# A change to a kernel

A Trainium2 kernel in raw Bass. Each change is traced through the code before it is run; then its result is given, and at the end why.

## The inputs

From the reference program:

~~~python
D_MODEL = 1024
BATCH = 1
SEQ = 256
DEPTH = 2
EXPAND = 2
MIX_W = EXPAND * D_MODEL
A_W = MIX_W // 2
B_W = MIX_W - A_W
POOL_WINDOWS = (2, 4, 8, 16)
POOL_GROUPS = len(POOL_WINDOWS)
POOL_CH = A_W // POOL_GROUPS
CONV_K = 31
IN0_W = A_W + 2 * B_W + MIX_W
HEAD_DIM = 64
N_HEADS = D_MODEL // HEAD_DIM
ATT_W = N_HEADS * HEAD_DIM
IN1_W = 4 * ATT_W
MOBA_BLOCK = 256
MOBA_TOPK = 3
Q_CHUNK = 32
N_EVEN = (DEPTH + 1) // 2
N_ODD = DEPTH // 2
EPS = 1e-6
kernel_name = "hybrid_pool_conformer_moba_block"
_drawn_inputs = setup_inputs
def setup_inputs(seed: int = 0) -> dict:
    key = jax.random.key(seed)
    ks = jax.random.split(key, 20)
    f32 = jnp.float32
    nrm = lambda k, shape, scale: jax.random.normal(k, shape, f32) * scale
    return {
        "x": nrm(ks[0], (BATCH, SEQ, D_MODEL), 1.0),
        "norm0_g": 1.0 + nrm(ks[1], (N_EVEN, D_MODEL), 0.05),
        "w_in0": nrm(ks[2], (N_EVEN, D_MODEL, IN0_W), D_MODEL ** -0.5),
        "pool_w": nrm(ks[3], (N_EVEN, POOL_GROUPS, POOL_CH, POOL_CH), POOL_CH ** -0.5),
        "pool_scale": 1.0 + nrm(ks[4], (N_EVEN, A_W), 0.1),
        "conv_w": nrm(ks[5], (N_EVEN, CONV_K, B_W), CONV_K ** -0.5),
        "conv_b": nrm(ks[6], (N_EVEN, B_W), 0.02),
        "cnorm_g": 1.0 + nrm(ks[7], (N_EVEN, B_W), 0.05),
        "cnorm_b": nrm(ks[8], (N_EVEN, B_W), 0.02),
        "w_out0": nrm(ks[9], (N_EVEN, MIX_W, D_MODEL), 0.5 * MIX_W ** -0.5),
        "norm1_g": 1.0 + nrm(ks[10], (N_ODD, D_MODEL), 0.05),
        "w_in1": nrm(ks[11], (N_ODD, D_MODEL, IN1_W), D_MODEL ** -0.5),
        "q_norm_g": 1.0 + nrm(ks[12], (N_ODD, HEAD_DIM), 0.05),
        "k_norm_g": 1.0 + nrm(ks[13], (N_ODD, HEAD_DIM), 0.05),
        "w_out1": nrm(ks[14], (N_ODD, ATT_W, D_MODEL), 0.5 * ATT_W ** -0.5),
    }
def setup_inputs(seed=0):
    import zlib
    import numpy as np
    out = dict(_drawn_inputs(seed))
    spreads = {}
    factors = {'norm0_g': 3.293,
     'pool_scale': 3.115,
     'conv_b': 8.0,
     'cnorm_g': 7.703,
     'cnorm_b': 8.0,
     'norm1_g': 6.1,
     'q_norm_g': 8.0,
     'k_norm_g': 8.0}
    for name, (base, spread) in spreads.items():
        noise = np.random.default_rng([zlib.crc32(name.encode()), seed]).standard_normal(out[name].shape)
        drawn = base * np.exp(spread * noise) if base else spread * noise
        out[name] = __import__('jax').numpy.asarray(drawn.astype(out[name].dtype))
    for name, factor in factors.items():
        out[name] = (out[name] * factor).astype(out[name].dtype)
    return out
~~~

## The kernel

This version passes the check below. Parts that the changes do not touch are left out, as marked.

~~~python
from contextlib import ExitStack
import concourse.bass as bass
from concourse import mybir
F32 = mybir.dt.float32
F32R = mybir.dt.float32r
ALU = mybir.AluOpType
ACT = mybir.ActivationFunctionType
AX_X = mybir.AxisListType.X
P = 128
S = 256
D = 1024
KD = D // P
TT = S // P
HEADS, DH = 16, 64
TAPS = 31
PAD = TAPS - 1
EPS = 1e-6
UNIT = 2048
UC = UNIT // KD
WINDOWS = (2, 4, 8, 16)
APAD = 16
FAR = 1.0e30
BG = [2 * i for i in range(4)]
BV = [2 * i + 1 for i in range(4)]
# ... lines 25 to 29 left out
OB = [25 + i for i in range(4)]
Z1 = [29 + i for i in range(4)]
KU = [33, 39]
QU = [35, 41]
VU = [37, 43]
# ... lines 35 to 42 stand in the diff
GQ, GK = 48, 49
CW = 50
NV = CW + KD * TAPS
IC = 0
DIST = IC + 4 * 15
# ... lines 48 to 50 left out
def cut_index(n):
    return sum(1 for m in range(n) if m not in NATIVE)
CUTS = [n for n in range(NU) if n not in NATIVE]
# ... lines 54 to 59 left out
def cut_slot(n):
    return cut_index(n) % 3 if n < Z1[0] else (n - Z1[0]) % 4
def released(n):
    return n + 1 if n < PAIRS[0] or n >= O1[0] else PAIRS[(n - PAIRS[0]) // 2] + 2
def slot_free(n):
    if n == Z1[3]:
        return released(OB[3])
    before = [m for m in CUTS if m < n and cut_slot(m) == cut_slot(n)]
    return released(before[-1]) if before else None
# ... lines 69 to 74 stand in the diff
def head_steps(octet):
    gap, to_turn, to_values, first = (4, 7, 10, 3) if octet == 0 else (3, 6, 9, 13)
    scores = [gap * i + first + octet * VAL_STEP for i in range(8)]
    return scores, [s + to_turn for s in scores], [s + to_values for s in scores]
# ... lines 79 to 87 left out
def conv_order():
    first = [(g, k) for g in (0, 2) for k in range(1, TAPS)]
    second = [(g, k) for g in (1, 3) for k in range(1, TAPS)]
    order = first[:LEAD]
    for i in range(len(second)):
        order += [second[i]] + first[LEAD + i:LEAD + i + 1]
    return order
def conv_plan():
    plan, last, used, count, rest = {}, {}, [], 0, conv_order()
    for n in range(BV[1], OA[0] + 1):
        plan[n] = []
        budget = LONG_SLOT if n in (A[2] + 1, ZB[0] + 1) else SLOT
        while rest and (budget > 0 or n == OA[0]):
# ... lines 101 to 106 left out
            if len(tiles) == 2 and k in PRODUCT_TAPS and pair < (n - 1) // 2 and A[0] - 3 <= n <= LAST_PRODUCT:
                count += 1
                plan[n].append((tiles, k, len(used), max(last.get(c, 0) for c in tiles), count))
# ... lines 110 to 112 left out
            else:
                for c in tiles:
                    count += 1
                    plan[n].append(((c,), k, None, last.get(c, 0), count))
# ... lines 117 to 122 left out
EARLY = (BG[0], BV[0]), (Z1[0], Z1[1])
def hybrid_trunk(nc, xT, w, vec, const, out):
    with ExitStack() as ctx:
        def sb(name, shape, dt=F32):
            return ctx.enter_context(nc.sbuf_tensor(name, shape, dt))
        def sem(name):
            return ctx.enter_context(nc.semaphore(name))
        raw = sb("raw", [P, RAW, UNIT])
        w_hi = sb("w_hi", [P, CUT, UNIT], F32R)
        w_lo = sb("w_lo", [P, CUT, UNIT], F32R)
        yb_hi, yb_lo = [w[:, CUT - 1, :].rearrange("p (c t) -> p c t", c=KD) for w in (w_hi, w_lo)]
        X = sb("X", [P, KD, S])
# ... lines 135 to 140 stand in the diff
        taps_lo = sb("taps_lo", [P, TAPS], F32R)
        u_hi = sb("u_hi", [P, PAD + S], F32R)
        u_lo = sb("u_lo", [P, PAD + S], F32R)
        root = sb("root", [P, S])
# ... lines 145 to 156 left out
        def part(n):
            nonlocal at
# ... lines 159 to 164 left out
        YP = part(KD * S).rearrange("p (c t) -> p c t", c=KD)
# ... lines 166 to 172 left out
        SQ = YP
# ... lines 174 to 186 left out
        si = part(2 * 8).rearrange("p (b c) -> p b c", b=2)
        nmax = part(2 * 2).rearrange("p (b c) -> p b c", b=2)
        den = part(2 * 2).rearrange("p (b c) -> p b c", b=2)
        rden = part(2 * 2).rearrange("p (b c) -> p b c", b=2)
# ... lines 191 to 197 stand in the diff
        hi_cut, lo_cut = sem("hi_cut"), sem("lo_cut")
        unit_done = sem("unit_done")
        sq_ready, folded = sem("sq_ready"), sem("folded")
        rms_sum = sem("rms_sum")
        root_ready, rinv_ready = sem("root_ready"), sem("rinv_ready")
        h_ready, hhi_ready, hlo_ready = sem("h_ready"), sem("hhi_ready"), sem("hlo_ready")
        late = sem("late")
        taps_cut, uhi_ready, ulo_ready = sem("taps_cut"), sem("uhi_ready"), sem("ulo_ready")
        diag_ready, conv_done, conv_out = sem("diag_ready"), sem("conv_done"), sem("conv_out")
        sig_ready, u_ready = sem("sig_ready"), sem("u_ready")
        a_ready, win, pooled, phi_ready, plo_ready = (
            sem("a_ready"), sem("win"), sem("pooled"), sem("phi_ready"), sem("plo_ready"))
        sz_ready, yp_ready = sem("sz_ready"), sem("yp_ready")
        ya_ready, yahi_ready, yalo_ready = sem("ya_ready"), sem("yahi_ready"), sem("yalo_ready")
        first_tap, product_ready, tap = sem("first_tap"), sem("product_ready"), sem("tap")
        mean_sum, centred, normed, swished = sem("mean_sum"), sem("centred"), sem("normed"), sem("swished")
        yb_ready, ybhi_ready, yblo_ready = sem("yb_ready"), sem("ybhi_ready"), sem("yblo_ready")
        bank_closed, x_updated = sem("bank_closed"), sem("x_updated")
        sz1_ready = sem("sz1_ready")
        qk_sq, qk_ss, qk_sr, qk_si, qk_normed = (
            sem("qk_sq"), sem("qk_ss"), sem("qk_sr"), sem("qk_si"), sem("qk_normed"))
        qk_turned, qk_out, v_out = sem("qk_turned"), sem("qk_out"), sem("v_out")
        scored, neg_ready, exped, rden_ready, prob_ready = (
            sem("scored"), sem("neg_ready"), sem("exped"), sem("rden_ready"), sem("prob_ready"))
        p_turned, p_out, pv_done, oz_ready, ozhi_ready, ozlo_ready = (
            sem("p_turned"), sem("p_out"), sem("pv_done"), sem("oz_ready"), sem("ozhi_ready"), sem("ozlo_ready"))
        block = ctx.enter_context(nc.Block())
        def diagonals(k):
            pair = (ya_hi, ya_lo) if k < CONV_CUT else (yb_hi, yb_lo)
            c, a = (k % CONV_CUT) // 2, P * (k % 2)
            return [t[:, c, a:a + P] for t in pair]
        def column(c, n=1):
            return V_[:, c:c + n]
        def halves(t, slot, half):
# ... lines 232 to 240 stand in the diff
                        sp.wait_ge(unit_done, m + 1)
                    else:
                        sp.wait_ge(lo_cut, 2 * cut_index(m) + 2)
# ... lines 244 to 253 stand in the diff
            nc.gpsimd.memset(eps[:, :], EPS).then_inc(ones_set, 1)
            nc.gpsimd.memset(mhalf[:, :], -0.5).then_inc(pads_set, 1)
            nc.gpsimd.memset(U[:, :, 0:PAD], 0.0).then_inc(pads_set, 1)
            nc.gpsimd.memset(AP[:, :, 0:APAD], 0.0).then_inc(pads_set, 1)
            pool.wait_ge(vec_in, 16)
            pool.wait_ge(const_in, 16)
            nc.gpsimd.tensor_tensor(qscale[:, :], C_[:, QSC:QSC + KD], column(GQ).to_broadcast([P, KD]),
                                    ALU.mult).then_inc(qs_set, 1)
            pool.wait_ge(pads_set, 3)
            for r in range(8):
                pool.wait_ge(qk_ss, r + 1)
                nc.gpsimd.tensor_scalar(sr[:, r % 2, :], ss[:, r % 2, :], EPS, None, ALU.add).then_inc(qk_sr, 1)
# ... lines 266 to 268 left out
        def _(act):
            def cut_hi(n):
                if n >= NU or n in NATIVE:
                    return
                act.wait_ge(raw_in[n % RAW], 16 * (n // RAW + 1))
                if slot_free(n):
                    act.wait_ge(unit_done, slot_free(n))
                for half in range(2):
                    nc.scalar.copy(halves(w_hi, cut_slot(n), half), halves(raw, n % RAW, half)).then_inc(hi_cut, 1)
            def square(group, m, source):
                nc.scalar.activation(SQ[:, 2 * m:2 * m + 2, :], source[:, 2 * m:2 * m + 2, :], ACT.Square).then_inc(sq_ready, 1)
# ... lines 280 to 283 left out
            def prime(func):
                nonlocal primings
                nc.scalar.activation(primed[:, primings:primings + 1], eps[:, :], func)
                primings += 1
            def high_h(step, m):
                act.wait_ge(h_ready, 4 * step + m + 1)
                to = h_hi if step % 2 else ya_hi
                nc.scalar.copy(to[:, 2 * m:2 * m + 2, :], H[:, 2 * m:2 * m + 2, :]).then_inc(hhi_ready, 1)
            def late_gate(layer, i, dst, func, done):
                act.wait_ge(late, 2 * layer + i + 1)
                nc.scalar.activation(dst, dst, func).then_inc(done, 1)
            act.dma_start(V_[:, :], vec).then_inc(vec_in, 16)
# ... lines 296 to 321 stand in the diff
                        act.wait_ge(taps_cut, 2)
                        act.wait_ge(const_in, 16)
                        act.wait_ge(unit_done, BV[0] + 1)
                    build_diagonals((n - BUILD[0]) * PER_BUILD, (n - BUILD[0] + 1) * PER_BUILD)
                if n == ZA[0]:
                    act.wait_ge(tap, PRODUCT_USED[-1])
                if n - 1 in ZA:
                    i = n - 1 - ZA[0]
                    if OA[i] not in NATIVE:
                        act.wait_ge(ya_ready, i + 1)
                        nc.scalar.copy(ya_hi[:, 2 * i:2 * i + 2, :], SZ[:, 2 * i:2 * i + 2, :]).then_inc(yahi_ready, 1)
# ... lines 333 to 338 left out
                for tiles, k, product, _, _ in CONV_PLAN.get(n, ()):
# ... lines 340 to 343 left out
                    for i, c in enumerate(tiles):
                        last = nc.scalar.mul(PR[:, 2 * (product % PRODUCTS) + i, :], U[:, c, k:k + S],
                                             column(CW + TAPS * c + k))
                    last.then_inc(product_ready, 1)
                if n in BG:
                    i = n // 2
                    act.wait_ge(unit_done, n + 1)
                    if i >= 1:
                        act.wait_ge(u_ready, i)
                    nc.scalar.activation(SG[:, :], bank[n % 4][:, :], ACT.Sigmoid).then_inc(sig_ready, 1)
                if n in BG[1:] or n == A[0]:
                    for c in (n - 2, n - 1):
# ... lines 356 to 359 left out
                        else:
                            nc.scalar.activation(V[:, c, :], U[:, c, 0:S], ACT.Identity, bias=column(CB + c),
                                                 scale=column(CW + TAPS * c)).then_inc(first_tap, 1)
                if n in A:
                    g = n - A[0]
                    act.wait_ge(unit_done, n + 1)
# ... lines 366 to 369 left out
                    nc.scalar.copy(AP[:, :, APAD:APAD + S],
                                   bank[n % 4][:, :].rearrange("p (c t) -> p c t", c=2)).then_inc(a_ready, 1)
                if n in ZB or n in ZA:
                    i = n - ZB[0] if n in ZB else n - ZA[0]
                    c = (KD if n in ZB else 0) + 2 * i
                    act.wait_ge(unit_done, n + 1)
                    nc.scalar.activation(SZ[:, c:c + 2, :], bank[n % 4][:, :].rearrange("p (c t) -> p c t", c=2),
                                         ACT.Silu).then_inc(sz_ready, 1)
                if n == ZB[1]:
                    act.wait_ge(conv_done, 2)
                    nc.scalar.activation(V[:, CONV_PE, :], bank[5][:, 0:S], ACT.Identity,
                                         bias=column(CB + CONV_PE)).then_inc(conv_out, 1)
                if n == PW:
                    act.wait_ge(unit_done, n + 1)
                    act.wait_ge(plo_ready, 4)
                    for e in range(KD):
                        nc.scalar.mul(YP[:, e, :], bank[4 + e // 2][:, S * (e % 2):S * (e % 2) + S],
                                      column(PS + e)).then_inc(yp_ready, 1)
# ... lines 388 to 396 left out
            for m in range(5):
                for c in (2 * m, 2 * m + 1) if m < 4 else ():
                    act.wait_ge(normed, m + 1)
                    nc.scalar.activation(V[:, c, :], V[:, c, :], ACT.Silu, bias=column(CBETA + c),
                                         scale=column(CG + c)).then_inc(swished, 1)
# ... lines 402 to 407 left out
            for m in range(4):
                act.wait_ge(x_updated, m + 1)
# ... lines 410 to 430 left out
            def heads_hi(pair):
                act.wait_ge(oz_ready, pair + 1)
                nc.scalar.copy(ya_hi[:, pair, :], oz[:, pair % 2, :]).then_inc(ozhi_ready, 1)
# ... lines 434 to 444 left out
            for i, n in enumerate(Z1):
# ... lines 446 to 450 left out
                else:
                    act.wait_ge(unit_done, n + 1)
                    nc.scalar.activation(to, bank[n % 4][:, :].rearrange("p (c t) -> p c t", c=2),
                                         ACT.Silu).then_inc(sz1_ready, 1)
            def qk_squares(n, octet, isq):
                for t in range(TT):
                    r = 4 * octet + 2 * isq + t
                    act.wait_ge(unit_done, n + t + 1)
# ... lines 459 to 462 left out
            def qk_turn_out(octet, isq, half):
                act.wait_ge(qk_turned, 4 * octet + 2 * isq + half + 1)
                if isq:
                    act.wait_ge(qs_set, 1)
                for c in (2 * half, 2 * half + 1):
                    a = 4 * octet + c
                    nc.scalar.mul((qT if isq else kT)[:, octet, c, :], TR[:, (c % 2) * S:(c % 2) * S + S],
                                  qscale[:, a:a + 1] if isq else column(GK)).then_inc(qk_out, 1)
            def value_out(octet):
                n = VU[octet]
                for t in range(TT):
                    act.wait_ge(unit_done, n + t + 1)
                    nc.scalar.copy(vv[:, octet, t, :], bank[(n + t) % 4][:, :]).then_inc(v_out, 1)
            for octet in range(2):
                for u, n in enumerate((KU[octet], QU[octet], VU[octet])):
                    for i in range(16):
                        s = 16 * u + i
                        for half in range(2):
                            if s == KT_AT[half]:
                                qk_turn_out(octet, 0, half)
                            if s == QT_AT[half]:
                                qk_turn_out(octet, 1, half)
                        attention_step(s + STEPS * (octet - 1))
                        if i in CUT_HI_AT:
                            cut_hi(n + 2 + CUT_HI_AT.index(i))
# ... lines 488 to 491 left out
            for s in range(STEPS, STEPS + 40):
                attention_step(s)
                if s == STEPS + 2:
                    cut_hi(O1[2])
                if s == STEPS + 6:
                    cut_hi(O1[3])
        @block.vector
        def _(dve):
            def cut_lo(n, parts=(0, 1)):
                if n >= NU or n in NATIVE:
                    return
                s = cut_index(n)
                for half in parts:
                    dve.wait_ge(hi_cut, 2 * s + half + 1)
                    nc.vector.tensor_tensor(halves(w_lo, cut_slot(n), half), halves(raw, n % RAW, half),
# ... lines 507 to 516 stand in the diff
            folds = 0
            def fold(group, pairs):
                nonlocal folds
                steps = ((0, 4, 4), (0, 2, 2), (0, 1, 1)) if pairs == 4 else ((0, 2, 2), (0, 4, 2))
                for i, (a, b, n) in enumerate(steps):
                    if pairs == 4 and i == 0:
                        dve.wait_ge(sq_ready, 4 * group + 4)
                    elif pairs == 3:
                        dve.wait_ge(sq_ready, 4 * group + i + 2)
                    if i:
                        dve.wait_ge(folded, folds)
                    nc.vector.tensor_tensor(SQ[:, a:a + n, :], SQ[:, a:a + n, :], SQ[:, b:b + n, :],
                                            ALU.add).then_inc(folded, 1)
                    folds += 1
            def take_inverse(n):
# ... lines 532 to 546 stand in the diff
                dve.wait_ge(unit_done, n + 1)
                nc.vector.tensor_tensor(dst, bank[n % 4][:, :].rearrange("p (c t) -> p c t", c=2),
# ... lines 549 to 568 stand in the diff
                dve.wait_ge(a_ready, g + 1)
                src = AP
                count = sum(lv + 2 for lv in range(g))
                for lv in range(g + 1):
                    shift = 1 << lv
                    lo = APAD if lv == g else 2 * shift
                    dst = (W1, W2)[lv % 2]
                    if lv:
                        dve.wait_ge(win, count + lv)
                    nc.vector.tensor_tensor(dst[:, :, lo:APAD + S], src[:, :, lo:APAD + S],
                                            src[:, :, lo - shift:APAD + S - shift], ALU.add).then_inc(win, 1)
                    src = dst
# ... lines 581 to 583 left out
                nc.vector.scalar_tensor_tensor(YP[:, 2 * g:2 * g + 2, F:S], src[:, :, APAD + F:APAD + S], 1.0 / width,
                                               AP[:, :, APAD + F:APAD + S], ALU.mult, ALU.subtract)
                if g == 0:
                    dve.wait_ge(const_in, 16)
                nc.vector.tensor_tensor(FX[:, :, 0:F], src[:, :, APAD:APAD + F], inv, ALU.mult).then_inc(win, 1)
# ... lines 589 to 591 left out
            def taps(n):
                for tiles, k, product, ready, _ in CONV_PLAN.get(n, ()):
# ... lines 594 to 598 left out
                    if product is None:
                        nc.vector.scalar_tensor_tensor(V[:, c, :], U[:, c, k:k + S], column(CW + TAPS * c + k),
                                                       V[:, c, :], ALU.mult, ALU.add).then_inc(tap, 1)
                    else:
                        dve.wait_ge(product_ready, product + 1)
                        b = 2 * (product % PRODUCTS)
                        nc.vector.tensor_tensor(V[:, c:c + 2, :], V[:, c:c + 2, :], PR[:, b:b + 2, :],
                                                ALU.add).then_inc(tap, 1)
# ... lines 607 to 614 left out
            for n in range(1, OA[0] + 1):
# ... lines 616 to 618 left out
                if m in BV:
                    i = m // 2
                    dve.wait_ge(sig_ready, i + 1)
                    dve.wait_ge(unit_done, m + 1)
# ... lines 623 to 627 left out
                    nc.vector.tensor_tensor(U[:, 2 * i:2 * i + 2, PAD:PAD + S], value, SG2, ALU.mult).then_inc(u_ready, 1)
# ... lines 629 to 639 left out
                if m in ZA:
# ... lines 641 to 643 left out
                    nc.vector.tensor_tensor(SZ[:, 2 * i:2 * i + 2, :], SZ[:, 2 * i:2 * i + 2, :],
                                            YP[:, 2 * i:2 * i + 2, :], ALU.mult).then_inc(ya_ready, 1)
# ... lines 646 to 649 left out
                if m in ZA and OA[i] not in NATIVE:
                    dve.wait_ge(yahi_ready, pairs_cut(OA, i + 1))
                    nc.vector.tensor_tensor(ya_lo[:, 2 * i:2 * i + 2, :], SZ[:, 2 * i:2 * i + 2, :],
                                            ya_hi[:, 2 * i:2 * i + 2, :].bitcast(F32), ALU.subtract).then_inc(yalo_ready, 1)
            fold(1, 4)
            cut_lo(OA[0] + 3)
            take_inverse(2)
            dve.wait_ge(sq_ready, 8)
            def normalise(m):
                nc.vector.tensor_tensor(V[:, 2 * m:2 * m + 2, :], V[:, 2 * m:2 * m + 2, :],
                                        rinv[:, :].unsqueeze(1).to_broadcast([P, 2, S]), ALU.mult).then_inc(normed, 1)
            def gate_yb(m):
                dve.wait_ge(swished, 2 * m + 2)
                nc.vector.tensor_tensor(SZ[:, KD + 2 * m:KD + 2 * m + 2, :], SZ[:, KD + 2 * m:KD + 2 * m + 2, :],
                                        V[:, 2 * m:2 * m + 2, :], ALU.mult).then_inc(yb_ready, 1)
            def low_yb(m):
                if OB[m] in NATIVE:
# ... lines 667 to 673 left out
            cut_lo(OB[0], (0,))
# ... lines 675 to 677 left out
            cut_lo(OB[0], (1,))
            gate_yb(1)
            normalise(3)
            low_yb(1)
            for m in (2, 3):
                gate_yb(m)
# ... lines 684 to 700 stand in the diff
                    low_h(2, m - 1)
                if m == 2:
                    fold(2, 3)
            cut_lo(Z1[1])
            take_inverse(3)
            cut_lo(Z1[2])
            over_rms(1)
            cut_lo(Z1[3])
            def head_bias(h):
# ... lines 710 to 713 left out
                for t, (a, b) in enumerate(((0, 128), (128, 384))):
                    nc.vector.tensor_tensor_reduce(neg[:, h % 2, a:b], dist[:, a:b], SC[h % 2][:, a:b], slope, 3.0e38,
                                                   ALU.add, ALU.min,
                                                   nmax[:, h % 2, t:t + 1]).then_inc(neg_ready, 1)
            def head_scale(h):
# ... lines 719 to 721 left out
                for t, (a, b) in enumerate(((0, 128), (128, 384))):
                    nc.vector.tensor_scalar(prob[:, h % 2, a:b], prob[:, h % 2, a:b], rden[:, h % 2, t:t + 1], None,
                                            ALU.mult).then_inc(prob_ready, 1)
            def heads_gate(pair):
# ... lines 726 to 731 left out
                nc.vector.tensor_tensor(oz[:, pair % 2, :], PV[:, 0:S], SZ1[:, pair, :], ALU.mult).then_inc(oz_ready, 1)
# ... lines 733 to 749 left out
            for i, n in enumerate(Z1):
                if i > 1:
                    cut_lo(n + 2)
                if n in EARLY[1]:
                    scale_late(1, i, SZ1[:, 2 * i:2 * i + 2, :])
            def qk_sums(r):
                dve.wait_ge(qk_sq, r + 1)
                nc.vector.tensor_reduce(ss[:, r % 2, :], sq1[:, :].rearrange("p (h d) -> p h d", d=DH),
                                        AX_X, ALU.add).then_inc(qk_ss, 1)
            def qk_norm(n, r):
                t = r % 2
                src = bank[(n + t) % 4][:, :].rearrange("p (h d) -> p h d", d=DH)
# ... lines 762 to 764 left out
                nc.vector.tensor_tensor(qn[:, t, :].rearrange("p (h d) -> p h d", d=DH), src,
                                        si[:, t, :].unsqueeze(2).to_broadcast([P, 8, DH]),
                                        ALU.mult).then_inc(qk_normed, 1)
            for octet in range(2):
                for u, n in enumerate((KU[octet], QU[octet], VU[octet])):
                    for i in range(16):
                        attention_step(16 * u + i + STEPS * (octet - 1))
                        for half in range(2):
                            if u and i == SUM_AT[half]:
                                qk_sums(4 * octet + 2 * (u - 1) + half)
                            if u and i == NORM_AT[half]:
                                qk_norm(n - 2, 4 * octet + 2 * (u - 1) + half)
                            if i == CUT_LO_AT[half]:
                                cut_lo(n + 2 + half)
            for s in range(STEPS, STEPS + 40):
                attention_step(s)
                if s == STEPS + 2:
# ... lines 782 to 789 stand in the diff
                (wh, wl), (ah, al) = stationary, moving
                nc.tensor.matmul(dst, wh, ah, start=start, stop=False, skip_group_check=True)
                nc.tensor.matmul(dst, wh, al, start=False, stop=False, skip_group_check=True)
                return nc.tensor.matmul(dst, wl, ah, start=False, stop=stop, skip_group_check=True)
            def arrived(n, half):
                if n in NATIVE:
                    if half == 0:
                        pe.wait_ge(raw_in[n % RAW], 16 * (n // RAW + 1))
                else:
                    pe.wait_ge(lo_cut, 2 * cut_index(n) + half + 1)
            def piece(n, a, b):
# ... lines 801 to 821 stand in the diff
                    last.then_inc(unit_done, 1)
            def token_step(n, k, t):
                if k % 4 == 0 and t == 0:
                    arrived(n, k // 4)
# ... lines 826 to 828 left out
                ah, al = h_hi[:, k, t * P:t * P + P], h_lo[:, k, t * P:t * P + P]
                last = product(bank[(n + t) % 4][:, :].rearrange("p (b c) -> p b c", b=2), (ah, al), (wh, wl),
                               k == 0, k == KD - 1)
                if k == KD - 1:
                    last.then_inc(unit_done, 1)
            def out_product(n, kt, m, y, tile, acc, start, stop):
                a = kt * D + m * P
                wr, wp = piece(n, a, a + P)
                y_hi, y_lo = y
                dst = bank[acc + m // 2][:, S * (m % 2):S * (m % 2) + S]
                if n in NATIVE:
                    return nc.tensor.matmul(dst, wr, SZ[:, (KD if n in OB else 0) + tile, :],
                                            start=start and m % 2 == 0, stop=stop, skip_group_check=True)
                return product(dst, wp,
                               (y_hi[:, tile, :], y_lo[:, tile, :]), start and m % 2 == 0, stop)
            pe.wait_ge(ones_set, 1)
            for _ in range(WARM):
                nc.tensor.matmul(bank[7][:, 0:P], ones[:, :], ones[:, :], start=True, stop=True, skip_group_check=True)
            def square_sums(folds, tiles, dst, last):
                if folds:
                    pe.wait_ge(folded, folds)
                else:
                    pe.wait_ge(sq_ready, 12)
                for c in tiles:
                    summed = nc.tensor.matmul(dst[:, 0:S], ones[:, :], SQ[:, c, :], start=(c == 0),
                                              stop=(last and c == tiles[-1]), skip_group_check=True)
                if last:
                    summed.then_inc(rms_sum, 1)
            def conv_taps(a, b):
                pe.wait_ge(ulo_ready, 1)
                pe.wait_ge(diag_ready, 2 * b)
                for k in range(a, b):
                    last = product(bank[5][:, 0:S], diagonals(k), (u_hi[:, k:k + S], u_lo[:, k:k + S]),
                                   k == 0, k == TAPS - 1)
                last.then_inc(conv_done, 1)
            for n in range(PW):
                if n >= 4:
                    m = n - 4
                    if m in BG and m not in EARLY[0]:
                        pe.wait_ge(sig_ready, m // 2 + 1)
                    elif m in BG:
                        pe.wait_ge(late, 1)
                    elif m in BV:
                        pe.wait_ge(u_ready, m // 2 + 1)
# ... lines 873 to 881 stand in the diff
            for g in range(4):
                if g % 2 == 0:
                    arrived(n, g // 2)
                pe.wait_ge(plo_ready, g + 1)
# ... lines 886 to 888 left out
                for ct in range(2):
                    for e in range(2):
                        a = (2 * g + ct) * UC + e * P
                        wr, wp = piece(n, a, a + P)
                        last = product(bank[4 + g][:, e * S:e * S + S], wp,
                                       (yb_hi[:, 2 * g + ct, :], yb_lo[:, 2 * g + ct, :]), ct == 0 and e == 0, ct == 1)
            last.then_inc(unit_done, 1)
            for n in ZA:
                if n != ZA[3]:
                    pe.wait_ge(sz_ready, n - ZA[0] + 2)
                for k in range(KD):
                    channel_step(n, k)
            def channel_mean(tiles):
                for c in tiles:
# ... lines 903 to 906 left out
                    last = nc.tensor.matmul(bank[1][:, 0:S], ones[:, :], V[:, c, :], start=(c == CONV_PE), stop=(c == 6),
                                            skip_group_check=True)
# ... lines 909 to 911 left out
            for i, n in enumerate(OA):
                if n in NATIVE:
                    pe.wait_ge(ya_ready, i + 1)
                else:
                    pe.wait_ge(yalo_ready, pairs_cut(OA, i + 1))
                for kt in range(2):
                    arrived(n, kt)
# ... lines 919 to 925 stand in the diff
                    channel_mean((CONV_PE, 0, 1, 2, 3, 4, 5, 6))
            for i in range(2):
                n = OB[i]
                if n in NATIVE:
# ... lines 930 to 936 left out
                last.then_inc(unit_done, 1)
            def closing(units, y, first_tile, acc, ready):
                pe.wait_ge(ready[0], ready[1])
                for n in units:
                    assert n not in NATIVE
                    arrived(n, 1)
                for m in range(KD):
                    for u, n in enumerate(units):
                        for kt in range(2):
                            last = out_product(n, kt, m, y, first_tile + 2 * u + kt, acc, False, u == len(units) - 1 and kt == 1)
                        if m == KD - 1 and u == 0 and len(units) == 2:
                            last.then_inc(unit_done, 1)
                    if m % 2 == 1 and m < KD - 1:
                        last.then_inc(bank_closed, 1)
                last.then_inc(unit_done, 1)
            closing(OB[2:], (yb_hi, yb_lo), 4, 4, (yblo_ready, pairs_cut(OB, 4)))
            for n in Z1:
                if n % 4 == 0:
                    pe.wait_ge(root_ready, 3)
# ... lines 956 to 962 stand in the diff
                r = 4 * octet + 2 * isq
                pe.wait_ge(qk_normed, r + 2)
                turn_bank_free()
                for c in range(2):
                    for t in range(TT):
                        a = (2 * half + c) * P
                        last = nc.tensor.transpose(TR[:, c * S + t * P:c * S + t * P + P], qn[:, t, a:a + P], ident)
                last.then_inc(qk_turned, 1)
                turned.append(("qk", 2 * (r + half + 1)))
# ... lines 972 to 976 left out
            def head_scores(h):
# ... lines 978 to 981 left out
                nc.tensor.matmul(SC[h % 2][:, 0:P], qT[r:r + DH, j, c, 0:P], kT[r:r + DH, j, c, 0:P],
                                 start=True, stop=True, skip_group_check=True)
                nc.tensor.matmul(SC[h % 2][:, P:P + S], qT[r:r + DH, j, c, P:S], kT[r:r + DH, j, c, :],
                                 start=False, stop=True, skip_group_check=True).then_inc(scored, 1)
            def head_turn(h):
                pe.wait_ge(prob_ready, 2 * h + 2)
                turn_bank_free()
                for i, (a, b) in enumerate(((0, 0), (128, 128), (256, 256))):
# ... lines 990 to 992 left out
            def head_values(h):
# ... lines 994 to 1001 left out
                nc.tensor.matmul(PV[r:r + DH, P:S], vv[:, j, 1, a:a + DH], pT[:, h % 2, S:S + P],
                                 start=False, stop=True, skip_group_check=True).then_inc(pv_done, 1)
# ... lines 1004 to 1013 left out
            def pair_banks_free(n, t):
                m = n - 4
                if m in Z1:
                    pe.wait_ge(sz1_ready, m + t - Z1[0] + 1)
# ... lines 1018 to 1022 left out
            for octet in range(2):
                for u, n in enumerate((KU[octet], QU[octet], VU[octet])):
                    for i in range(16):
                        s = 16 * u + i
                        for half in range(2):
                            if s == KT_AT[half]:
                                turn_qk(octet, 0, half)
                            if s == QT_AT[half]:
                                turn_qk(octet, 1, half)
# ... lines 1032 to 1037 left out
            for i in range(3):
                n = O1[i]
                for kt in range(2):
                    pe.wait_ge(ozlo_ready, 2 * i + kt + 1)
                    arrived(n, kt)
                    for m in [2, 3, 4, 5, 6, 7, 0, 1]:
# ... lines 1044 to 1048 left out
                        last = out_product(n, kt, m, (ya_hi, ya_lo), 2 * i + kt, 0, i == 0 and kt == 0, False)
                last.then_inc(unit_done, 1)
# ... lines 1051 to 1054 left out
            arrived(O1[3], 0)
            for m in range(KD):
                out_product(O1[3], 0, m, (ya_hi, ya_lo), 6, 0, False, False)
            pe.wait_ge(ozlo_ready, 8)
# ... lines 1059 to 1065 stand in the diff
    import numpy as np
    import concourse.bacc as bacc
    from concourse.bass_utils import run_bass_kernel_spmd
    def tiles(v):
        return np.asarray(v).reshape(KD, P).T
    def columns(wt, c):
        return np.asarray(wt)[0][:, c:c + UC].reshape(KD, P, UC).transpose(1, 0, 2).reshape(P, UNIT)
    def rows(wt, i):
        return np.asarray(wt)[0][2 * P * i:2 * P * (i + 1)].reshape(2, P, D).transpose(1, 0, 2).reshape(P, UNIT)
# ... lines 1075 to 1079 left out
    units += [np.asarray(pool_w)[0].reshape(4, 2, P, UC).transpose(2, 0, 1, 3).reshape(P, UNIT)]
# ... lines 1081 to 1109 left out
~~~

## The check

Each version is built for the chip and then run in the instruction-level simulator with its race detector on. The run must end, and the outputs must be finite and agree with the reference within bounds. A version can fail by a data race, a semaphore race, a deadlock, NaN or inf, wrong values, a read of memory that it has not written, or a refusal by the build. The simulator fills memory that was never written with NaN and refuses most reads of bytes that still belong to an earlier tile.

## Change 1, to the kernel above

~~~diff
--- before.py
+++ after.py
@@ -35,8 +35,8 @@
 PAIRS = [33 + 2 * i for i in range(6)]
 O1 = [45 + i for i in range(4)]
 NU = 49
-NATIVE = frozenset((0, 5, 7, 9, 11, 13, 15, 17, 21, 22, 25))
-WARM = 20
+NATIVE = frozenset((0, 1, 5, 7, 9, 11, 13, 15, 17, 21, 22, 25))
+WARM = 15
 RAW = 4
 CUT = 4
 G0, PS, CB, CG, CBETA, G1 = (8 * i for i in range(6))
@@ -69,6 +69,7 @@
 def pairs_cut(units, i):
     return sum(1 for n in units[:i] if n not in NATIVE)
 STEPS = 48
+CLOSED = (0, 2), (2, 4), (4, 6), (6, 7), (7, 8)
 CUT_HI_AT, CUT_LO_AT = (3, 9), (5, 11)
 SUM_AT, NORM_AT = (0, 1), (5, 8)
 KT_AT, QT_AT = (28, 32), (STEPS - 5, STEPS - 3)
@@ -135,6 +136,8 @@
         H = sb("H", [P, KD, S])
         h_hi = sb("h_hi", [P, KD, S], F32R)
         h_lo = sb("h_lo", [P, KD, S], F32R)
+        with nc.sbuf_tensor("H0", [P, KD, S], F32) as H0:
+            pass
         ya_hi = sb("ya_hi", [P, KD, S], F32R)
         ya_lo = sb("ya_lo", [P, KD, S], F32R)
         taps_hi = sb("taps_hi", [P, TAPS], F32R)
@@ -191,7 +194,9 @@
         assert at <= 12800
         bank = [ctx.enter_context(nc.psum_tensor(f"bank{i}", [P, 512], F32)) for i in range(8)]
         TR, SC, PV = bank[4], (bank[5], bank[6]), bank[7]
-        x_in = [sem(f"x_in{i}") for i in range(2)]
+        x_in = [sem(f"x_in{i}") for i in range(4)]
+        first_in = [sem(f"first_in{i}") for i in range(3)]
+        second_in = sem("second_in")
         vec_in, const_in, stored = sem("vec_in"), sem("const_in"), sem("stored")
         raw_in = [sem(f"raw_in{i}") for i in range(RAW)]
         ones_set, pads_set, qs_set = sem("ones_set"), sem("pads_set"), sem("qs_set")
@@ -232,9 +237,15 @@
             return t[:, slot, half * (UNIT // 2):(half + 1) * (UNIT // 2)]
         @block.sync
         def _(sp):
-            for i in range(2):
-                sp.dma_start(X[:, 4 * i:4 * i + 4, :], xT[:, 4 * i:4 * i + 4, :]).then_inc(x_in[i], 16)
-            for n in range(NU):
+            for i in range(4):
+                a = i * UNIT // 4
+                sp.dma_start(X[:, 2 * i:2 * i + 2, :], xT[:, 2 * i:2 * i + 2, :]).then_inc(x_in[i], 16)
+                sp.dma_start(raw[:, 0, a:a + UNIT // 4], w[0, :, a:a + UNIT // 4]).then_inc(
+                    first_in[i] if i < 3 else raw_in[0], 16)
+            for half in range(2):
+                sp.dma_start(halves(raw, 1, half), halves(w.rearrange("n p c -> p n c"), 1, half)).then_inc(
+                    raw_in[1] if half else second_in, 16)
+            for n in range(2, NU):
                 m = n - RAW
                 if m >= 0:
                     if m in NATIVE:
@@ -244,10 +255,10 @@
                 sp.dma_start(raw[:, n % RAW, :], w[stored_at(n), :, :]).then_inc(raw_in[n % RAW], 16)
                 if n == 3:
                     sp.dma_start(C_[:, :], const).then_inc(const_in, 16)
-            for m in range(4):
+            for m, (a, b) in enumerate(CLOSED):
                 sp.wait_ge(x_updated, 4 + m + 1)
-                sp.dma_start(out[:, 2 * m:2 * m + 2, :], X[:, 2 * m:2 * m + 2, :]).then_inc(stored, 16)
-            sp.wait_ge(stored, 64)
+                sp.dma_start(out[:, a:b, :], X[:, a:b, :]).then_inc(stored, 16)
+            sp.wait_ge(stored, 16 * len(CLOSED))
         @block.gpsimd
         def _(pool):
             nc.gpsimd.memset(ones[:, :], 1.0 / D).then_inc(ones_set, 1)
@@ -296,26 +307,25 @@
             act.wait_ge(ones_set, 2)
             prime(ACT.Sqrt)
             for m in range(4):
-                if m % 2 == 0:
-                    act.wait_ge(x_in[m // 2], 16)
+                act.wait_ge(x_in[m], 16)
                 square(0, m, X)
-            for m in range(4):
-                high_h(0, m)
-            cut_hi(1)
+            act.wait_ge(vec_in, 16)
             nc.scalar.copy(taps_hi[:, :], column(CW + TAPS * CONV_PE, TAPS)).then_inc(taps_cut, 1)
             take_root(bank[4], 1)
             prime(ACT.Sigmoid)
+            for m in range(2):
+                high_h(1, m)
             cut_hi(2)
-            for m in range(4):
+            for m in range(2, 4):
                 high_h(1, m)
-            cut_hi(CUTS[2])
+            cut_hi(3)
             late_gate(0, 0, SG[:, :], ACT.Sigmoid, sig_ready)
             def build_diagonals(first, last):
                 for k in range(first, min(last, TAPS)):
                     for part, t in zip(diagonals(k), (taps_hi, taps_lo)):
                         nc.scalar.mul(part, ident, t[:, k:k + 1].bitcast(F32)).then_inc(diag_ready, 1)
             for n in range(1, OA[0] + 1):
-                if n + 2 != CUTS[2]:
+                if n + 2 != 3:
                     cut_hi(n + 2)
                 if n in BUILD:
                     if n == BUILD[0]:
@@ -507,10 +517,11 @@
                                             halves(w_hi, cut_slot(n), half).bitcast(F32), ALU.subtract).then_inc(lo_cut, 1)
             def gained(layer, m):
                 for c in (2 * m, 2 * m + 1):
-                    last = nc.vector.tensor_scalar(H[:, c, :], X[:, c, :], column((G0, G1)[layer] + c), None, ALU.mult)
+                    last = nc.vector.tensor_scalar((H0, H)[layer][:, c, :], X[:, c, :], column((G0, G1)[layer] + c),
+                                                   None, ALU.mult)
                 last.then_inc(h_ready, 1)
             def low_h(step, m):
-                dve.wait_ge(hhi_ready, 4 * step + m + 1)
+                dve.wait_ge(hhi_ready, 4 * (step - 1) + m + 1)
                 hi, lo = (h_hi, h_lo) if step % 2 else (ya_hi, ya_lo)
                 nc.vector.tensor_tensor(lo[:, 2 * m:2 * m + 2, :], H[:, 2 * m:2 * m + 2, :],
                                         hi[:, 2 * m:2 * m + 2, :].bitcast(F32), ALU.subtract).then_inc(hlo_ready, 1)
@@ -532,15 +543,13 @@
                 dve.wait_ge(root_ready, n)
                 nc.vector.reciprocal(rinv[:, :], root[:, :]).then_inc(rinv_ready, 1)
                 dve.wait_ge(rinv_ready, n)
-            def over_rms(layer):
-                if layer == 0:
-                    dve.wait_ge(unit_done, BG[0] + 1)
-                for m in range(5):
-                    if m < 4:
-                        nc.vector.tensor_tensor(H[:, 2 * m:2 * m + 2, :], H[:, 2 * m:2 * m + 2, :],
+            def over_rms(layer, first=0, last=4):
+                for m in range(first, last + 1):
+                    if m < last:
+                        nc.vector.tensor_tensor(H[:, 2 * m:2 * m + 2, :], (H0, H)[layer][:, 2 * m:2 * m + 2, :],
                                                 rinv[:, :].unsqueeze(1).to_broadcast([P, 2, S]),
                                                 ALU.mult).then_inc(h_ready, 1)
-                    if m:
+                    if m > first:
                         low_h(2 * layer + 1, m - 1)
             def scale_late(layer, i, dst):
                 n = EARLY[layer][i]
@@ -549,20 +558,27 @@
                                         rinv[:, :].unsqueeze(1).to_broadcast([P, 2, S]), ALU.mult).then_inc(late, 1)
             SG2 = SG[:, :].rearrange("p (c t) -> p c t", c=2)
             dve.wait_ge(vec_in, 16)
+            def fold_squares(a, b, n, squares):
+                nonlocal folds
+                dve.wait_ge(sq_ready, squares)
+                if folds:
+                    dve.wait_ge(folded, folds)
+                nc.vector.tensor_tensor(SQ[:, a:a + n, :], SQ[:, a:a + n, :], SQ[:, b:b + n, :], ALU.add).then_inc(folded, 1)
+                folds += 1
             for m in range(4):
-                if m % 2 == 0:
-                    dve.wait_ge(x_in[m // 2], 16)
+                dve.wait_ge(x_in[m], 16)
                 gained(0, m)
-            fold(0, 4)
-            for m in range(4):
-                low_h(0, m)
-            cut_lo(1)
+                if m:
+                    fold_squares(0, 2 * m, 2, m + 1)
+            fold_squares(0, 1, 1, 4)
             dve.wait_ge(taps_cut, 1)
             nc.vector.tensor_tensor(taps_lo[:, :], column(CW + TAPS * CONV_PE, TAPS), taps_hi[:, :].bitcast(F32),
                                     ALU.subtract).then_inc(taps_cut, 1)
             take_inverse(1)
-            cut_lo(2)
-            over_rms(0)
+            over_rms(0, 0, 2)
+            cut_lo(2, (0,))
+            over_rms(0, 2, 4)
+            cut_lo(2, (1,))
             scale_late(0, 0, SG2)
             def window_sums(g):
                 width = WINDOWS[g]
@@ -684,17 +700,17 @@
                 low_yb(m)
             for n in range(OB[1], Z1[1]):
                 cut_lo(n)
-            def residual(m, layer):
+            def residual(m):
                 if m < 3:
-                    dve.wait_ge(bank_closed, 3 * layer + m + 1)
+                    dve.wait_ge(bank_closed, m + 1)
                 else:
-                    dve.wait_ge(unit_done, (Z1[0], NU)[layer])
+                    dve.wait_ge(unit_done, Z1[0])
                 nc.vector.tensor_tensor(X[:, 2 * m:2 * m + 2, :], X[:, 2 * m:2 * m + 2, :],
-                                        bank[(4, 0)[layer] + m][:, :].rearrange("p (c t) -> p c t", c=2),
+                                        bank[4 + m][:, :].rearrange("p (c t) -> p c t", c=2),
                                         ALU.add).then_inc(x_updated, 1)
             for m in range(5):
                 if m < 4:
-                    residual(m, 0)
+                    residual(m)
                     dve.wait_ge(x_updated, m + 1)
                     gained(1, m)
                 if m:
@@ -782,8 +798,14 @@
                     cut_lo(O1[2])
                 if s == STEPS + 6:
                     cut_lo(O1[3])
-            for m in range(4):
-                residual(m, 1)
+            for i, (a, b) in enumerate(CLOSED):
+                if i < len(CLOSED) - 1:
+                    dve.wait_ge(bank_closed, 3 + i + 1)
+                else:
+                    dve.wait_ge(unit_done, NU)
+                added = bank[a // 2][:, S * (a % 2):S * (a % 2) + S * (b - a)]
+                nc.vector.tensor_tensor(X[:, a:b, :], X[:, a:b, :], added.rearrange("p (c t) -> p c t", c=b - a),
+                                        ALU.add).then_inc(x_updated, 1)
         @block.tensor
         def _(pe):
             def product(dst, stationary, moving, start, stop):
@@ -801,21 +823,26 @@
                 s = cut_slot(n)
                 return raw[:, n % RAW, a:b], (w_hi[:, s, a:b], w_lo[:, s, a:b])
             def channel_step(n, k, h_wait=None):
-                if k % 4 == 0:
+                if k % 4 == 0 and n not in EARLY[0]:
                     arrived(n, k // 4)
-                if h_wait == 0 and n in NATIVE:
-                    if k % 2 == 0:
-                        pe.wait_ge(h_ready, k // 2 + 1)
+                if n in EARLY[0] and k % 2 == 0:
+                    pe.wait_ge(h_ready, k // 2 + 1)
+                    if n == BV[0] and k == 0:
+                        pe.wait_ge(second_in, 16)
+                    elif n == BV[0] and k == 4 or n == BG[0] and k == 6:
+                        pe.wait_ge(raw_in[n], 16)
+                    elif n == BG[0]:
+                        pe.wait_ge(first_in[k // 2], 16)
                 elif h_wait is not None and k % 2 == 0:
-                    pe.wait_ge(hlo_ready, 4 * h_wait + k // 2 + 1)
-                hi, lo = (ya_hi, ya_lo) if n in EARLY[0] + EARLY[1] else (h_hi, h_lo)
+                    pe.wait_ge(hlo_ready, 4 * (h_wait - 1) + k // 2 + 1)
+                hi, lo = (ya_hi, ya_lo) if n in EARLY[1] else (h_hi, h_lo)
                 for c in range(2):
                     a = k * UC + c * P
                     wr, wp = piece(n, a, a + P)
                     dst = bank[n % 4][:, c * S:c * S + S]
                     start, stop = k == 0 and c == 0, k == KD - 1
                     if n in NATIVE:
-                        last = nc.tensor.matmul(dst, wr, H[:, k, :], start=start, stop=stop, skip_group_check=True)
+                        last = nc.tensor.matmul(dst, wr, (H0 if n in EARLY[0] else H)[:, k, :], start=start, stop=stop, skip_group_check=True)
                     else:
                         last = product(dst, wp, (hi[:, k, :], lo[:, k, :]), start, stop)
                 if k == KD - 1:
@@ -873,9 +900,9 @@
                     elif m in A:
                         pe.wait_ge(a_ready, m - A[0] + 1)
                 for k in range(KD):
-                    channel_step(n, k, {0: 0, 1: 0, 2: 1}.get(n))
-                    if n == 0 and k == 3:
-                        square_sums(3, (0,), bank[4], True)
+                    channel_step(n, k, {2: 1}.get(n))
+                    if n == 0 and k == 7:
+                        square_sums(4, (0,), bank[4], True)
                 if n in (A[2], ZB[0]):
                     conv_taps(*((0, CONV_CUT) if n == A[2] else (CONV_CUT, TAPS)))
             n = PW
@@ -919,7 +946,7 @@
                     for m in range(KD):
                         last = out_product(n, kt, m, (ya_hi, ya_lo), 2 * i + kt, 4, i == 0 and kt == 0, False)
                     if i == 2 and kt == 0:
-                        square_sums(6, (0,), bank[2], True)
+                        square_sums(7, (0,), bank[2], True)
                 last.then_inc(unit_done, 1)
                 if i == 0:
                     pe.wait_ge(sz_ready, 6)
@@ -956,7 +983,7 @@
                 for k in range(KD):
                     channel_step(n, k, {Z1[0]: 2, Z1[2]: 3}.get(n))
                     if n == Z1[0] and k == 1:
-                        square_sums(8, (0, 1), bank[0], False)
+                        square_sums(9, (0, 1), bank[0], False)
                     if n == Z1[0] and k == 2:
                         square_sums(0, (6, 7), bank[0], True)
             def turn_qk(octet, isq, half):
@@ -1059,7 +1086,7 @@
             arrived(O1[3], 1)
             for m in range(KD):
                 last = out_product(O1[3], 1, m, (ya_hi, ya_lo), 7, 0, False, True)
-                if m % 2 == 1:
+                if m + 1 in [b for _, b in CLOSED]:
                     last.then_inc(bank_closed if m < KD - 1 else unit_done, 1)
 def kernel(x, norm0_g, w_in0, pool_w, pool_scale, conv_w, conv_b, cnorm_g, cnorm_b, w_out0,
            norm1_g, w_in1, q_norm_g, k_norm_g, w_out1):
~~~

### Trace

**1. The diff in order.**
- NATIVE gains unit 1; WARM goes 20→15; CLOSED lists five output ranges.
- H0 is taken and released just before `ya_hi`.
- `x_in` has 4 semaphores; `first_in` (3) and `second_in` are new.
- SP loads X in four parts, `raw[:, 0]` in quarters, `raw[:, 1]` in halves, and stores the output in five pieces.
- ACT drops `high_h(0, m)` and `cut_hi(1)`, and interleaves `high_h(1, m)` with `cut_hi(2)`.
- DVE: `gained(0)` writes H0, `low_h` counts from step 1, `over_rms(0)` goes H0→H in two parts, and squares fold through `fold_squares`.
- DVE tail: five additions from banks 0 to 3.
- PE: units 0 and 1 read H0; fold counts become 4, 7, 9; the last unit signals at m = 1, 3, 5, 6, 7.

**2. H0's bytes.** `with nc.sbuf_tensor("H0", ...) as H0: pass` releases [P, 8, 256] F32, 8192 bytes a partition. The next allocation, `ya_hi`, has the same size, so the intended address is shared. Can `ya_hi` be written while H0 is needed? Its first writer is now `build_diagonals`, behind `act.wait_ge(unit_done, BV[0] + 1)` = 2, which covers the matmuls of units 0 and 1. The DVE reads in `over_rms(0)` raise `h_ready` to 8, and `high_h(1, 3)` waits for 4+3+1 = 8 earlier on ACT. Both readers are closed.

**3. H0 before its reads.** PE waits `h_ready` 1, 2, 3, 4 at k = 0, 2, 4, 6. For the DVE read in `over_rms(0)`, program order alone is not enough: the Trainium skill's VectorE page says the drain does not secure a same-engine read after write. The chain is `h_ready` 4 at PE k = 6, then `rms_sum`, `root_ready`, and `take_inverse(1)`. That orders it. The removed `unit_done` wait protected H from in-place overwriting; source and destination now differ for layer 0.

**4. First loads.** Quarter i is columns 512i to 512i+511, which are k = 2i and 2i+1 with UC = 256. Unit 0 waits `first_in[0..2]` at k = 0, 2, 4 and `raw_in[0]` at k = 6. Unit 1 waits `second_in` at k = 0 and `raw_in[1]` at k = 4; k = 2 lies in the first half. Each `raw_in` gets a single 16 here, so unit 4's 32 and unit 5's 32 remain right. Their loads wait `unit_done` 1 and 2. The definition of `stored_at` is left out, so agreement with `w[0]` and `w[1]` is not visible.

**5. Squares.** m = 1 adds tiles 2,3 into 0,1 after `sq_ready` 2; m = 2 adds 4,5; m = 3 adds 6,7; the last adds tile 1 into tile 0. Each fold waits the previous count. `folded` ends at 4, then `fold(1, 4)` gives 7 and `fold(2, 3)` gives 9, matching 4, 7, 9. The PE wait at k = 7 depends only on ACT, DVE, GpSimd's memsets of `ones` and `eps`, and loads. ACT's `taps_hi` copy lost its indirect order behind `vec_in`; `act.wait_ge(vec_in, 16)` supplies it.

**6. The split normalisation.** DVE raises `h_ready` to 6 and needs `hhi_ready` 2; ACT supplies both before `cut_hi(2)`. `cut_lo(2, (0,))` needs `hi_cut` 1 since `cut_index(2)` = 0, and ACT gives it without DVE's help beyond `h_ready` 6. DVE then raises 7 and 8, ACT copies parts 2 and 3, and `low_h` waits 3 and 4. PE unit 2 waits `hlo_ready` 1..4 and `lo_cut` 1, 2. Steps 2 and 3 use 5..8 and 9..12 on both sides. No cycle.

**7. Cut slots.** Before unit 29, reuse still means the third cut unit earlier, only relabelled. CUTS begins 2, 3, 4, 6, so `cut_hi(4)` has no predecessor and `cut_hi(6)` waits 3. Unit 27 has index 15 (slot 0), 28 has 16 (slot 1), 26 has 14 (slot 2). Hence unit 29 now waits `unit_done` 28 instead of 27, unit 30 waits 29, and unit 31 waits 27. Could 28 lock against ACT? It comes in `closing`, which needs all `yb` cuts and units 27, 28; DVE issues these before `cut_lo(29)`. ACT's exact place for `cut_hi(29)` is among omitted lines, so this stays unproved but is not a finding.

**8. Tail counts.** `closing` leaves `bank_closed` at 3. The last unit increments at m = 1, 3, 5, 6, giving 4, 5, 6, 7, and m = 7 gives `unit_done` 49. DVE waits 4, 5, 6, 7 and NU = 49. `x_updated` runs from 4 to 9 and SP waits 5 to 9; `stored` waits 80 for five stores. The counts agree.

**9. Tail banks.** `out_product` is called with acc = 0, so `dst = bank[acc + m // 2][:, S * (m % 2):S * (m % 2) + S]`. m = 0,1 use bank 0; 2,3 bank 1; 4,5 bank 2. Each of these is closed whole before its DVE addition. m = 6 writes bank 3 columns 0..255 and m = 7 writes bank 3 columns 256..511. The piece (6, 7) gives `added` = `bank[3][:, 0:256]`, read after `bank_closed` 7, the increment of m = 6's last matmul. Directly after it PE issues three m = 7 matmuls into the same bank 3.

Is there a wait between them? The PE loop prints only `last = out_product(O1[3], 1, m, ...)` and the increment; no wait on `x_updated` or any DVE semaphore. DVE for i = 3 waits only `bank_closed`, 3+3+1 = 7. Thus a VectorE read of bank 3, all 128 partitions, is unordered with TensorE writes there.

Do disjoint columns rescue it? The Trainium skill's PSUM page says they do not: a TensorE write and a VectorE read on one bank and quadrant collide even at disjoint columns, and the hardware raises an error instead of stalling. Before, the increment at odd m closed bank 3 through `unit_done` before any read. Piece (7, 8) waits `unit_done` 49 and is ordered.

**10. Weighing.** The early hunks hold on the printed lines, with H0's alias the riskiest of them and closed by the waits of step 2. The unseen place of `cut_hi(29)` is a lesser doubt. The finding of step 9 stands on every schedule: nothing orders the read of bank 3 against m = 7's writes, and both become ready together. The forecast is a PSUM bank conflict in the final unit; the remaining chance of passing is that the detector compares bytes and not banks.

Verdict before the run: it fails with a data race (chance of passing: 27 in 100).

### Result

The version failed with a data race.

~~~text
PsumBankConflict: PSUM bank conflict (core 0): DVE READ(bank3) and the earlier PE WRITE(bank3) both use PSUM bank 3, partitions 0-31, and nothing orders them: the earlier instruction is PE instruction #1946 and engine DVE is only synchronized with PE instructions through #1943.
Prior Instruction I-4112 :  PE Matmult out=[dt.float32@bank3_set+256:[[512, 128], [1, 256]]] in=[dt.float32r@ya_hi_set+1792:[[2048, 128], [1, 256]], dt.float32r@w_lo_set+8064:[[8192, 128], [1, 128]]] start_tensor_calc=False stop_tensor_calc=True tile_size=(128, 128) tile_position=(0, 0)  update:S[unit_done]++1
Current Instruction I-1866 : DVE TensorTensor wait:S[bank_closed]>=7 out=[dt.float32@X_set+1536:[[2048, 128], [1, 256]]] in=[dt.float32@X_set+1536:[[2048, 128], [1, 256]], dt.float32@bank3_set:[[512, 128], [1, 256]]] op=AluOpType.add  update:S[x_updated]++1
~~~

## Trying a fix

Step 9 found this fault. DVE's `bank_closed` >= 7 covers PE through #1943, the end of m = 6; #1946, with `unit_done`, ends m = 7 in bank 3. Both last additions need `unit_done` >= `NU`, which keeps the five pieces and their stores.

~~~diff
--- before.py
+++ after.py
@@ -800,5 +800,5 @@
                     cut_lo(O1[3])
             for i, (a, b) in enumerate(CLOSED):
-                if i < len(CLOSED) - 1:
+                if b < KD - 1:
                     dve.wait_ge(bank_closed, 3 + i + 1)
                 else:
~~~

The bounds 2, 4 and 6 still wait for `bank_closed` 4, 5 and 6; 7 and 8 wait for `unit_done` 49, after every write to bank 3. The seventh `bank_closed` increment loses its waiter, but follows the counted ones on PE, so it should not race. `x_updated` still ends at 9 and `stored` at 80. The main risk is a value error or a fault in the omitted lines that the first stop hid. Chance of passing: 91 in 100.

The patched version passed the check.

The patched version passed, with change 1's other hunks kept; that is the simulator's word, as it was not run on a chip. The patch cures the fault: both additions from bank 3 now follow m = 7's last matmul. It gives up the intended overlap of the (6, 7) addition and its store with m = 7's matmuls. The `bank_closed` increment at m = 6 stays but has no waiter.

## Why change 1 failed

The deciding rule is on the Trainium skill's PSUM page: a TensorE write and a VectorE read on one bank and quadrant collide even at disjoint columns. Before the change, `if m % 2 == 1` signalled only after both tiles of a bank, and `residual(3, 1)` waited for `unit_done` 49.

A run on the chip would go wrong if the accesses overlap: the page reports `PSUM_COLLISION` and wrong data for colliding readers. Not run there.

The trace in hindsight. The forecast of a PSUM bank conflict in the final unit was right. Step 9 decided it and holds: it found both tiles in one bank and no wait on PE to keep m = 7 behind the read.

Step 10's doubt that the detector "compares bytes and not banks" is settled: the reported columns are disjoint. Steps 4 and 7 left `stored_at` and the place of `cut_hi(29)` open; the patched version keeps both, so neither fails this check. Step 2 rested partly on left-out ACT lines holding no earlier write of `ya_hi`, and step 3 on the unprinted body of `take_root`; the pass agrees with both, though no run tested those hunks alone.

To carry over. When an evacuation of PSUM is cut finer, check every matmul into the bank and quadrants that a piece reads, not merely those into its own columns: each must come before the piece's signal, or be held back until the read is done.
